# A change to a kernel

A Trainium2 kernel in raw Bass. Each change is traced through the code before it is run; then its result is given, and at the end why.

## The inputs

From the reference program:

~~~python
D_MODEL = 1024
BATCH = 1
SEQ = 128
DEPTH = 2
DEC_BATCH = 1
DEC_SEQ = 512
PAST_LEN = 128
GRID_W = 64
ATT_HEADS = 8
ATT_QK_DIM = 64
ATT_V_DIM = 2 * ATT_QK_DIM
ATT_QK_WIDTH = ATT_HEADS * 2 * ATT_QK_DIM
ATT_WIDTH = ATT_HEADS * ATT_V_DIM
ROPE_BASE = 10000.0
ROPE_AXIS_DIM = ATT_QK_DIM // 2
Q_BLOCK = 128
CONV_WIDTH = D_MODEL
CONV_K = 3
REC_HEADS = 8
REC_DK = 128
REC_DV = D_MODEL // REC_HEADS
REC_KW = REC_HEADS * REC_DK
REC_WIDTH = REC_HEADS * REC_DV
REC_CHUNK = 32
N_BRANCH = 3
PEER_HEADS = 8
PEER_N_KEYS = 128
PEER_N_EXPERTS = PEER_N_KEYS * PEER_N_KEYS
PEER_KEY_DIM = 256
PEER_HALF = PEER_KEY_DIM // 2
PEER_TOPK = 16
PEER_BLOCK = 128
LN_EPS = 1e-5
DEEPNORM_ALPHA = (2 * DEPTH) ** 0.25
DEEPNORM_BETA = (8 * DEPTH) ** -0.25
IN_SIZES = (ATT_QK_WIDTH, ATT_QK_WIDTH, ATT_WIDTH,
            CONV_WIDTH, CONV_WIDTH, CONV_WIDTH,
            REC_KW, REC_KW, REC_KW, REC_WIDTH, REC_WIDTH,
            N_BRANCH * D_MODEL)
W_IN_COLS = sum(IN_SIZES)
~~~

The reference program's inputs, by name, type and shape:

~~~text
x_prompt: float32 [1, 128, 1024]
x_sample: float32 [1, 512, 1024]
c: float32 [1, 1024]
cache_attn_k: float32 [1, 2, 128, 8, 128]
cache_attn_v: float32 [1, 2, 128, 8, 128]
state_hgrn: float32 [1, 2, 2, 8, 128, 128]
c_ctx: float32 [1024]
mod_w: float32 [2, 1024, 6144]
mod_b: float32 [2, 6144]
w_in: float32 [2, 1024, 14336]
attn_lambda: float32 [2, 4, 64]
attn_subln: float32 [2, 128]
conv_w: float32 [2, 3, 1024]
conv_b: float32 [2, 1024]
rec_lb: float32 [2, 2, 1024]
rec_norm: float32 [2, 128]
w_branch: float32 [2, 3, 1024, 1024]
w_out: float32 [2, 1024, 1024]
ln_g: float32 [2, 2, 1024]
ln_b: float32 [2, 2, 1024]
peer_wq: float32 [2, 1024, 2048]
peer_keys: float32 [2, 8, 2, 128, 128]
peer_u: float32 [2, 16384, 1024]
peer_v: float32 [2, 16384, 1024]
~~~

## The kernel

This version passes the check below. Parts that the changes do not touch are left out, as marked.

~~~python
import math
from contextlib import ExitStack, contextmanager
import numpy as np
import concourse.bass as bass
from concourse import mybir
F32 = mybir.dt.float32
F32R = mybir.dt.float32r
U32 = mybir.dt.uint32
ALU = mybir.AluOpType
ACT = mybir.ActivationFunctionType
AX = mybir.AxisListType
P = 128
D = 1024
KT = D // P
DEPTH = 2
LAT = 512
CTX = 128
TOK = LAT + CTX
NB = TOK // P
CHUNK = 512
HALF = CHUNK // 2
HEADS = 8
QK = 64
SCALE = QK ** -0.5
LEVELS = 7
EXPERTS = 128 * 128
PH = 8
TOPK = 16
EPS = 1e-5
ALPHA = (2 * DEPTH) ** 0.25
# ... lines 31 to 36 left out
class Steps:
    def __init__(self, eng, sem, base=0):
        self.eng, self.sem, self.base, self.n = eng, sem, base, 0
    def mark(self, ins):
        self.n += 1
        ins.then_inc(self.sem, 1)
        return self.base + self.n
    def __call__(self, ins):
        self.eng.wait_ge(self.sem, self.mark(ins))
@contextmanager
def stage(nc, *names):
    with ExitStack() as ctx:
        sems = [ctx.enter_context(nc.semaphore(n)) for n in names]
        nums = sorted(s.num for s in sems)
        starts = [n for n in nums if n - 1 not in nums]
        ends = [n + 1 for n in nums if n + 1 not in nums]
        with nc.Block(no_gpsimd_drain=True) as block:
            yield block, sems
        for a, b in zip(starts, ends):
            nc.all_engine_barrier(sems_to_clear=range(a, b))
class Job:
    def __init__(self, weights, act_split, channel_major, engine, evac, after_on=None, after=None, after_all=False):
        self.weights, self.act_split, self.channel_major = weights, act_split, channel_major
        self.engine, self.evac, self.after_on, self.after, self.after_all = engine, evac, after_on, after, after_all
# ... lines 61 to 63 left out
        self.rows, self.out_split, self.column, self.ident = rows, out_split, column, ident
        self.tiles = NB
class Beside:
# ... lines 67 to 71 left out
    def vector_first(self, dve, step):
        pass
    def scalar_first(self, act):
        pass
# ... lines 76 to 81 stand in the diff
    def finish(self, sp):
        pass
def bank_pair(ps):
# ... lines 85 to 87 left out
def low_part(nc, low, full, high):
    return nc.vector.tensor_tensor(low, full, high.bitcast(F32), ALU.subtract)
def projections(nc, name, jobs, ring, beside=None, then=None):
    beside = beside or Beside()
# ... lines 92 to 94 left out
    for r, (job, e) in enumerate(runs):
# ... lines 96 to 101 left out
    with ExitStack() as ctx:
        psum = [ctx.enter_context(nc.psum_tensor(f"{name}_ps{i}", [P, 1024], F32)) for i in range(4)]
        w_high = [ctx.enter_context(nc.sbuf_tensor(f"{name}_wh{i}", [P, KT, HALF], F32R)) for i in range(2)]
        w_low = [ctx.enter_context(nc.sbuf_tensor(f"{name}_wl{i}", [P, KT, HALF], F32R)) for i in range(2)]
        with stage(nc, f"{name}_w0", f"{name}_w1", f"{name}_tile", f"{name}_free0", f"{name}_free1",
# ... lines 107 to 127 left out
            def _(sp):
                beside.load(sp)
                for c, job in enumerate(weighted[1:], 1):
                    if c >= 2:
                        sp.wait_ge(low_done, splits(2 * (c - 2) + 1))
                    sp.dma_start(ring[c % 2][:], job.weights).then_inc(w_loaded[c % 2], 16)
                beside.finish(sp)
                if then is not None:
                    assert len(weighted) % 2 == 0
                    sp.wait_ge(low_done, splits(2 * (len(weighted) - 2) + 1))
                    sp.dma_start(ring[0][:], then).then_inc(next_in, 16)
                    sp.wait_ge(next_in, 16)
# ... lines 140 to 216 left out
            def _(dve):
# ... lines 218 to 225 left out
                for r, (job, e) in enumerate(runs):
                    if isinstance(job, Turn):
                        for t, b in tiles_of(r):
                            at = slice(b * P, (b + 1) * P)
                            dve.wait_ge(turn_high, turns_to[r] + b + 1)
                            nc.vector.scalar_tensor_tensor(job.out_split[1][:, :, at], eight(psum[t % 4]), job.column,
                                                           job.out_split[0][:, :, at].bitcast(F32), ALU.mult, ALU.subtract).then_inc(slot_free[t % 4], 1)
                        continue
                    for t, m in tiles_of(r):
# ... lines 235 to 241 stand in the diff
                        dve.wait_ge(tile_done, done_through[r])
                        split(half_of[r] + 2)
                beside.vector_last(dve)
            @block.gpsimd
            def _(pool):
                beside.prepare(pool)
                step = Steps(pool, pool_steps)
                for t, (r, m) in enumerate(tiles):
                    job, e = runs[r]
                    if isinstance(job, Job) and job.after_on == "gpsimd":
# ... lines 252 to 257 stand in the diff
def mod_weights(T, l, i):
    return T["mod_w"][l, i].rearrange("a p k n -> (a p) k n")
def mod_bias(T, l, i, n=1):
    return T["mod_b"][l, i:i + n].rearrange("a i p n -> p (a i) n")
def mod_store(eng, T, l, i, pieces, stored, n=1):
    rows = T["mod_rows"][l, :, CHUNK * i:CHUNK * (i + n)].rearrange("a q (i g n) -> g (a q) i n", g=MOD_GROUPS, n=P)
    for g in range(MOD_GROUPS):
        eng.dma_start(rows[g], pieces[32 * g:32 * g + 2]).then_inc(stored, 16)
def mod_row(T, l, cond, part):
    return T["mod_rows"][bass.ds(l, 1), cond, part * D:(part + 1) * D].to_broadcast([P, D])
# ... lines 268 to 272 left out
def begin(nc, T, h_split, ident, ring, main, room):
    high, low = h_split
    with ExitStack() as ctx:
        def sb(name, shape, dt=F32):
            return ctx.enter_context(nc.sbuf_tensor(name, shape, dt))
        lb_in, rows = sb("lb_in", [2, DEPTH, D]), sb("lb_out", [2, DEPTH, 2, D])
        top, total, sel = sb("lb_top", [2, 1, D]), sb("lb_total", [2, D]), sb("lb_sel", [2, DEPTH])
        cond, csilu = sb("mod_cond", [P, KT, 2]), sb("mod_csilu", [P, KT, 32])
        pieces = sb("mod_pieces", [P, FIRST_CHUNKS, P])
        more = sb("mod_w", [P, KT, CHUNK])
        flat = [t[:].rearrange("p k t -> p (k t)") for t in (main, room[0], room[1])]
        xb = [flat[0][:, b * D:(b + 1) * D] for b in range(NB)]
        vec = flat[1][:, 0:4 * D].rearrange("p (c j n) -> p c j n", c=2, j=2)
        bufs = [ring[0][:], ring[1][:], flat[2][:, 0:KT * CHUNK].rearrange("p (k n) -> p k n", k=KT), more[:]]
        ps_mod = ctx.enter_context(nc.psum_tensor("mod_ps", [P, FIRST_CHUNKS * P], F32))
        psum = [ctx.enter_context(nc.psum_tensor(f"mt_ps{i}", [P, D], F32)) for i in range(2)]
# ... lines 289 to 323 left out
            def _(pool):
                nc.gpsimd.memset(csilu[:], 0.0).then_inc(zeroed, 1)
            @block.scalar
            def _(act):
                act.wait_ge(zeroed, 1)
                act.wait_ge(cond_in, 16)
                act.activation(csilu[:, :, 0:2], cond[:], ACT.Silu).then_inc(silu_done, 1)
                act.wait_ge(dve_steps, 2)
                act.activation(lb_in[:], lb_in[:], ACT.Exp).then_inc(exped, 1)
                for b in range(NB):
                    act.wait_ge(transposed, b + 1)
                    act.activation(high[:, :, b * P:(b + 1) * P],
                                   psum[b % 2][:].rearrange("p (k t) -> p k t", k=KT), ACT.Copy).then_inc(high_done, 1)
            @block.tensor
            def _(pe):
                pe.wait_ge(silu_done, 1)
                for i in range(FIRST_CHUNKS):
                    pe.wait_ge(w_loaded[i], 16)
                    mod_multiply(nc, ps_mod[:, i * P:(i + 1) * P], csilu, bufs[i]).then_inc(tile_done, 1)
                pe.wait_ge(copied, 16)
                for b in range(NB):
                    pe.wait_ge(modulated, b + 1)
                    if b >= 2:
                        pe.wait_ge(low_done, b - 1)
                    for k in range(KT):
                        last = nc.tensor.transpose(psum[b % 2][:, k * P:(k + 1) * P], xb[b][:, k * P:(k + 1) * P], ident[:])
                    last.then_inc(transposed, 1)
# ... lines 351 to 381 left out
def merge_jobs(nc, l, T, branch, h_split, branch_split, sig, merged_t, merged_split=None):
    first = branch == 2
# ... lines 384 to 400 left out
    products = [Job(T["w_branch"][bass.ds(l, 1), branch, c].rearrange("a p k n -> (a p) k n"), branch_split, True,
                    "vector", product(c)) for c in range(2)]
# ... lines 403 to 410 left out
        self.nc, self.taps, self.weights, self.u = nc, taps, weights, u
# ... lines 412 to 422 left out
        out_split = [ctx.enter_context(nc.sbuf_tensor(f"conv_out_{part}", [P, KT, TOK], F32R)) for part in ("high", "low")]
        beside = ConvBeside(nc, cw, T["conv"][bass.ds(l, 1)].rearrange("a p k n -> (a p) k n"), u)
# ... lines 425 to 456 left out
        gates, products = merge_jobs(nc, l, T, 1, h_split, out_split, u[:, :, 0:TOK], merged_t)
# ... lines 458 to 462 left out
        def sb(name, shape):
            return ctx.enter_context(nc.sbuf_tensor(name, shape, F32))
# ... lines 465 to 482 left out
        def sb(name, shape):
            return ctx.enter_context(nc.sbuf_tensor(name, shape, F32))
# ... lines 485 to 583 left out
                def turn(n):
                    pe.wait_ge(mixed, n + 1)
                    if n:
                        pe.wait_ge(pt_ready, n)
                    for kb in range(width(n) // P):
                        last = nc.tensor.transpose(ps_t[:, kb * P:(kb + 1) * P], prob[n % 2][:, 0, kb * P:(kb + 1) * P], ident[:])
                    last.then_inc(transposed, 1)
# ... lines 591 to 705 left out
class NormBeside(Beside):
    names = ("column", "ms", "root", "ready")
    def __init__(self, nc, ctx, name, o_tok, scratch, weight, factor):
        def sb(n, shape):
            return ctx.enter_context(nc.sbuf_tensor(f"{name}_{n}", shape, F32))
        self.nc, self.o_tok, self.scratch, self.weight, self.factor = nc, o_tok, scratch, weight, factor
# ... lines 712 to 721 left out
        V, ms_done, root_done = self.nc.vector, self.S[1], self.S[2]
# ... lines 723 to 744 left out
class ScanHead:
    def __init__(self, ctx, nc, d):
        def sb(name, shape, dt=F32):
            return ctx.enter_context(nc.sbuf_tensor(f"scan{d}_{name}", shape, dt))
# ... lines 749 to 755 left out
        self.nc, self.T, self.d, self.lb, self.rows, self.kk, self.head = nc, T, d, lb, rows, kk, head
        self.first, self.n_halves = kk[:, block, 0:D // 2], halves
        self.spare = [kk[:, b, D // 2:D] for b in (0, 1, 2)]
    def load(self, sp):
        T, d, head = self.T, self.d, self.head
# ... lines 761 to 793 left out
def recurrent_branch(nc, l, T, h_split, q_t, o_tok, kk, ring, ident):
    with ExitStack() as ctx:
# ... lines 796 to 804 left out
        for d, first in enumerate((RFF, RFB)):
            with ExitStack() as bounds:
                head = ScanHead(bounds, nc, d)
                loop = bounds.enter_context(ExitStack())
                lb = loop.enter_context(nc.sbuf_tensor(f"rec_bounds{d}", [P, 2, D], F32))
# ... lines 810 to 830 left out
def recurrent_out(nc, l, T, h_split, o_tok, sig, merged_t, ring, ident):
    with ExitStack() as ctx:
        branch_split = [ctx.enter_context(nc.sbuf_tensor(f"rec_out_{part}", [P, KT, TOK], F32R)) for part in ("high", "low")]
        gate = merged_t[:].rearrange("p k t -> p (k t)").rearrange("p (b n) -> p b n", b=NB)
        beside = NormBeside(nc, ctx, "recm", o_tok, sig.rearrange("p k t -> p (k t)")[:, 0:D],
# ... lines 836 to 840 left out
        def times_gate(c):
            def after(step, m, half):
# ... lines 843 to 847 left out
                if h == HEADS - 1:
                    last.then_inc(beside.ready, 1)
            return after
        jobs = [Job(w_in(T, l, RG + c), h_split, False, "scalar", gated(c), "vector", times_gate(c)) for c in range(2)]
        gates, products = merge_jobs(nc, l, T, 2, h_split, branch_split, sig, merged_t)
# ... lines 853 to 872 stand in the diff
        beside = MixerEnd(nc, ctx, "attm", o_tok, scratch, T["subln"][bass.ds(l, 1), :].rearrange("a p -> p a"),
# ... lines 874 to 891 stand in the diff
    W = G * P
    UNITS, GROUPS = NB * HEADS, NB * HEADS // G
# ... lines 894 to 902 left out
    with ExitStack() as ctx:
        def sb(name, shape, dt=F32):
            return ctx.enter_context(nc.sbuf_tensor(f"scan{d}_{name}", shape, dt))
# ... lines 906 to 915 left out
        weights = [sb(f"w{j}", [P, 2 * P]) for j in range(2)]
        decay = sb("decay", [P, 8])
        ps_d = [ctx.enter_context(nc.psum_tensor(f"scan{d}_ps_d{j}", [P, 1024], F32)) for j in range(2)]
        ps_a = ctx.enter_context(nc.psum_tensor(f"scan{d}_ps_a", [P, 1024], F32))
        ps_o = [ctx.enter_context(nc.psum_tensor(f"scan{d}_ps_o{j}", [P, 512], F32)) for j in range(2)]
        def cols(t, h, n=1):
# ... lines 922 to 942 left out
        with stage(nc, "sc_in", "sc_gate", "sc_ln", "sc_high", "sc_low", "sc_span", "sc_exped", "sc_turned", "sc_kdec",
# ... lines 944 to 963 left out
                def turn(g):
                    x = turn_item(g)
                    ps = ps_d[x % 2]
                    if g:
                        pe.wait_ge(low_done, g)
                        pe.wait_ge(rest_ready, g)
                    if x >= 2:
                        pe.wait_ge(exped, x - 1)
                    for m, lfp in enumerate((lf_high, lf_low)):
                        nc.tensor.matmul(ps[:, 0:W], suffix[:], lfp[g % 2][:], start=m == 0, stop=m == 1)
                    for h in range(G):
                        last = nc.tensor.transpose(ps[:, 512 + h * P:512 + (h + 1) * P], cols(group(kk, g), h), ident[:])
                    last.then_inc(spans, 1)
# ... lines 977 to 1050 left out
            def _(pool):
                for g in range(1, GROUPS):
                    if g >= 2:
                        pool.wait_ge(low_done, g - 1)
                    nc.gpsimd.tensor_scalar(lf[:], group(kk, g), TINY, None, ALU.max).then_inc(gate_ready, 1)
                    pool.wait_ge(gate_ready, g)
                    nc.gpsimd.tensor_scalar(group(kk, g), group(kk, g), -1.0, 1.0, ALU.mult, ALU.add).then_inc(rest_ready, 1)
# ... lines 1058 to 1107 left out
            def _(dve):
                step = Steps(dve, dve_steps)
                V = nc.vector
                def low(g):
                    dve.wait_ge(high_done, g)
                    low_part(nc, lf_low[g % 2][:], lf[:], lf_high[g % 2][:]).then_inc(low_done, 1)
# ... lines 1114 to 1168 left out
                for q in range(PAIRS):
# ... lines 1170 to 1177 left out
                    if q:
                        carry(q - 1)
# ... lines 1180 to 1254 stand in the diff
            return ctx.enter_context(nc.sbuf_tensor(name, shape, dt))
        U_SLOTS = V_SLOTS = DIAGS = 8
        u_row, v_row = ([room[:].rearrange("p k n -> p (k n)")[:, s * D:(s + 1) * D] for room in rooms for s in range(4)] for rooms in (ring, early))
        used = [0, 0]
        def carve(i, *shape):
            size = math.prod(shape)
# ... lines 1261 to 1267 stand in the diff
        hit = carve(1, 2, TOPK * TOPK).rearrange("p a (i j) -> p a i j", i=TOPK)
        w_high, w_low = ([sb(f"ex_{n}{j}", [P, KT, HALF], F32R) for j in range(2)] for n in ("wh", "wl"))
# ... lines 1270 to 1277 left out
        top_f = sb("ex_topf", [P, 2, TOPK])
        best, pos = sb("ex_best", [P, TOPK]), sb("ex_pos", [P, TOPK], U32)
# ... lines 1280 to 1289 stand in the diff
        ps_q = ctx.enter_context(nc.psum_tensor("ex_ps_q", [P, 2, 2 * P], F32))
        ps_s = ctx.enter_context(nc.psum_tensor("ex_ps_s", [P, 512], F32))
        ps_h = ctx.enter_context(nc.psum_tensor("ex_ps_h", [P, D], F32))
# ... lines 1293 to 1296 left out
            h, b = where(n)
            return 3 * h + b // 2
# ... lines 1299 to 1333 stand in the diff
                for cond in range(2):
                    for j in range(2):
                        sp.dma_start(vec[:, cond, j, :], mod_row(T, l + 1, cond, j)).then_inc(vec_in, 16)
                for b in range(NB):
                    sp.wait_ge(x_done, b + 1)
# ... lines 1339 to 1341 left out
            def _(pool):
# ... lines 1343 to 1363 left out
            def _(dve):
                V = nc.vector
                def choose(n):
# ... lines 1367 to 1401 left out
                    step(V.tensor_reduce(num[:], hit[:], AX.X, ALU.add))
                    step(V.scalar_tensor_tensor(num[:, 0], num[:, 0], float(P), num[:, 1], ALU.mult, ALU.add))
                    V.tensor_scalar(index[n % 4][:], num[:, 0], base[:, bass.ds(l, 1)], None, ALU.add).then_inc(routed, 1)
# ... lines 1405 to 1429 stand in the diff
                    V.tensor_scalar(mv[:, b, 1:2], mv[:, b, 1:2], EPS, None, ALU.add).then_inc(var_done, 1)
                def inverse(part, b0, b1):
                    dve.wait_ge(root_done, part + 1)
                    tail(V.reciprocal(root[:, b0:b1], root[:, b0:b1]))
                def normalised(b):
                    x, h, cond = x_tok[:, b, :], h_new[:, b, :], b // (NB - 1)
                    tail(V.scalar_tensor_tensor(x, x, mv[:, b, 0:1], gb[:, 0, :], ALU.subtract, ALU.mult))
                    V.scalar_tensor_tensor(x, x, root[:, b:b + 1], gb[:, 1, :], ALU.mult, ALU.add).then_inc(x_done, 1)
                    dve.wait_ge(x_done, b + 1)
                    tail(V.tensor_tensor(h, x, vec[:, cond, 1, :], ALU.mult))
                    V.tensor_tensor(h, h, vec[:, cond, 0, :], ALU.add).then_inc(h_done, 1)
                def new_low_of(b):
# ... lines 1442 to 1452 stand in the diff
                    for s in range(TOPK):
                        row = u_row[s % U_SLOTS]
                        dve.wait_ge(u_in[s % U_SLOTS], (l * units + n) * 32 + 16 * (s // U_SLOTS + 1))
                        V.tensor_tensor_reduce(out=row, in0=row, in1=ps_h[:], scale=1.0, scalar=0.0, op0=ALU.mult,
                                               op1=ALU.add, accum_out=dot[n % 2][:, s:s + 1]).then_inc(u_used, 1)
                    dve.wait_ge(gelu_done, n + 1)
# ... lines 1459 to 1509 stand in the diff
                    act.activation(soft[n % 2][:], centred[n % 4][:], ACT.Exp, accum_out=total[n % 2][:])
                    act.wait_ge(u_used, TOPK * (n + 1))
# ... lines 1512 to 1520 stand in the diff
                            act.wait_ge(v_used, TOPK * n + s + 1 - DIAGS)
                        act.activation(diag[s % DIAGS], ident[:], ACT.Copy, scale=wgt[n % 2][:, s:s + 1]).then_inc(diag_ready, 1)
                        if s == TOPK // 2 - 2:
                            if n and n + LEAD < units and where(n + LEAD)[1] % 2 == 0:
                                turn(n + LEAD)
# ... lines 1526 to 1538 stand in the diff
                    h, b = where(n)
                    width = 2 * P if b < NB - 1 else P
                    job = query_job(n)
                    pe.wait_ge(low_done, h + 1)
# ... lines 1543 to 1561 left out
                def sums(n, s):
                    pe.wait_ge(v_in[s % V_SLOTS], (l * units + n) * 32 + 16 * (s // V_SLOTS + 1))
                    pe.wait_ge(diag_ready, TOPK * n + s + 1)
# ... lines 1565 to 1576 stand in the diff
                    for s in range(TOPK):
                        if s == 2 and n and n + LEAD < units and where(n + LEAD)[1] % 2 == 0:
# ... lines 1579 to 1596 left out
def trunk(nc, T, depth=DEPTH, stop=None):
    with ExitStack() as ctx:
        def sb(name, shape, dt=F32):
            return ctx.enter_context(nc.sbuf_tensor(name, shape, dt))
        ident = sb("ident", [P, P])
        main = sb("main", [P, KT, TOK])
# ... lines 1603 to 1608 stand in the diff
            return flat(t).rearrange("p (b n) -> p b n", b=NB)
        def by_channel(t):
            return flat(t).rearrange("p (k t) -> p k t", k=KT)
        y_tok = by_token(main)
        u_in = [ctx.enter_context(nc.semaphore(f"u_in{s}")) for s in range(TOPK // 2)]
        v_in = [ctx.enter_context(nc.semaphore(f"v_in{s}")) for s in range(TOPK // 2)]
        middle = token_rows(T["x_rows"])
        def rows(b):
            return T["y_sample"][b * P:(b + 1) * P, :] if b < NB - 1 else T["y_prompt"]
        begin(nc, T, h_split, ident, ring, main, rooms)
        with nc.Fori(0, depth) as l:
            recurrent_branch(nc, l, T, h_split, main, by_token(rooms[0]), by_token(rooms[1]), ring, ident)
# ... lines 1621 to 1633 stand in the diff
    levels = np.zeros((2, P, LEVELS + 1, P), np.float32)
    mask = np.zeros((2, P, LEVELS + 1, P), np.float32)
    s, t = np.meshgrid(np.arange(P), np.arange(P), indexing="ij")
    for a in range(LEVELS):
        half = 1 << a
# ... lines 1639 to 1651 left out
    half, quarter = QK // 2, QK // 4
# ... lines 1653 to 1716 left out
~~~

## The check

Each version is built for the chip and then run in the instruction-level simulator with its race detector on. The run must end, and the outputs must be finite and agree with the reference within bounds. A version can fail by a data race, a semaphore race, a deadlock, NaN or inf, wrong values, a read of memory that it has not written, or a refusal by the build. The simulator fills memory that was never written with NaN and refuses most reads of bytes that still belong to an earlier tile.

## Change 1, to the kernel above

~~~diff
--- before.py
+++ after.py
@@ -76,6 +76,8 @@
     def scalar_after_half(self, act, i):
         pass
     def vector_last(self, dve):
+        pass
+    def pool_last(self, pool, step):
         pass
     def pool_after_tile(self, pool, step, t):
         pass
@@ -235,7 +237,7 @@
                         if job.engine == "vector":
                             dve.wait_ge(tile_done, t + 1)
                             empty(dve, job, e, t, m, steps).then_inc(slot_free[t % 4], 1)
-                        elif job.after_on == "vector":
+                        if job.after_on == "vector":
                             dve.wait_ge(slot_free[t % 4], t // 4 + 1)
                             job.after(steps, m, e)
                     if half_of[r] + 2 < n_halves:
@@ -252,6 +254,7 @@
                         pool.wait_ge(slot_free[t % 4], t // 4 + 1)
                         job.after(step, m, e)
                     beside.pool_after_tile(pool, step, t)
+                beside.pool_last(pool, step)
 MOD_CHUNKS = 6 * D // CHUNK
 MOD_GROUPS = 4
 FIRST_CHUNKS = 2 * D // CHUNK
@@ -853,20 +856,39 @@
         turn = Turn(o_tok, branch_split, beside.column[:, 0:1], ident)
         projections(nc, "recm", jobs + [gates[0], turn, gates[1]] + products, ring, beside, w_in(T, l, ZC))
 class MixerEnd(AttentionBeside):
-    names = (*NormBeside.names, "gate", "residual")
-    def load_last(self, gate, gate_rows, turn, residual, x_rows, products):
+    names = (*NormBeside.names, "gate", "residual", "gb", "vec", "raw")
+    def load_last(self, gate, gate_rows, turn, residual, x_rows, products, spare, gb_rows, vec, vec_rows, raw, raw_rows):
         self.gate, self.gate_rows, self.turn = gate, gate_rows, turn
         self.residual, self.x_rows, self.products = residual, x_rows, products
+        self.spare, self.gb_rows, self.vec, self.vec_rows, self.raw, self.raw_rows = spare, gb_rows, vec, vec_rows, raw, raw_rows
     def finish(self, sp):
-        gate_in, done = self.S[4:6]
+        gate_in, x_in, gb_in, vec_in, raw_in = self.S[4:9]
         sp.wait_ge(self.tile_done, self.through(self.turn)[1])
         for cond in range(2):
             sp.dma_start(self.gate[:, cond, :], self.gate_rows(cond)).then_inc(gate_in, 16)
+        for j in range(2):
+            sp.dma_start(self.spare[:, j, :], self.gb_rows(j)).then_inc(gb_in, 16)
         self.all_empty(sp, self.through(self.products)[0])
         for b in range(NB):
-            sp.dma_start(self.residual[:, b, :], self.x_rows(b)).then_inc(done, 16)
-        sp.wait_ge(done, 16 * NB)
-def attention_out(nc, l, T, h_split, o_tok, sig, merged_t, y_tok, x_tok, rows, ring, ident):
+            sp.dma_start(self.residual[:, b, :], self.x_rows(b)).then_inc(x_in, 16)
+        sp.wait_ge(self.low_done, self.split_of(4))
+        for cond in range(2):
+            for j in range(2):
+                sp.dma_start(self.vec[:, cond, j, :], self.vec_rows(cond, j)).then_inc(vec_in, 16)
+        sp.wait_ge(self.low_done, self.split_of(5))
+        sp.dma_start(self.raw, self.raw_rows).then_inc(raw_in, 16)
+        sp.wait_ge(raw_in, 16)
+    def pool_last(self, pool, step):
+        gb_in, vec_in = self.S[6:8]
+        P_, vec, spare = self.nc.gpsimd, self.vec, self.spare
+        pool.wait_ge(gb_in, 32)
+        pool.wait_ge(vec_in, 64)
+        step(P_.tensor_scalar(vec[:, :, 1, :], vec[:, :, 1, :], 1.0, None, ALU.add))
+        for cond in range(2):
+            step(P_.tensor_tensor(spare[:, 2, :], spare[:, 1, :], vec[:, cond, 1, :], ALU.mult))
+            step(P_.tensor_tensor(vec[:, cond, 0, :], vec[:, cond, 0, :], spare[:, 2, :], ALU.add))
+            step(P_.tensor_tensor(vec[:, cond, 1, :], vec[:, cond, 1, :], spare[:, 0, :], ALU.mult))
+def attention_out(nc, l, T, h_split, o_tok, sig, merged_t, x_tok, norm, rows, ring, ident):
     with ExitStack() as ctx:
         branch_split = [ctx.enter_context(nc.sbuf_tensor(f"att_out_{part}", [P, KT, TOK], F32R)) for part in ("high", "low")]
         scratch = sig[:, KT // 2:, :].rearrange("p k t -> p (k t)")[:, 0:D]
@@ -874,18 +896,39 @@
                           T["lam_keep"][bass.ds(l, 1)].rearrange("a p n -> (a p) n"))
         gates, products = merge_jobs(nc, l, T, 0, h_split, branch_split, sig, merged_t, h_split)
         turn = Turn(o_tok, branch_split, beside.column[:, 0:1], ident)
-        gate = o_tok[:, 0:2, :]
+        gate, spare = o_tok[:, 0:2, :], o_tok[:, 2:NB, :]
+        stats, mv = norm
         def evac(c):
             def f(eng, ps, m, step, half):
                 cols = half_cols(c, half)
-                if c == 0 and half == 0 and m == 0:
-                    eng.wait_ge(beside.S[4], 32)
-                return nc.vector.tensor_tensor(y_tok[:, m, cols], ps[:, 0:HALF], gate[:, m // (NB - 1), cols], ALU.mult)
+                if c == 0 and half == 0:
+                    if m == 0:
+                        eng.wait_ge(beside.S[4], 32)
+                    eng.wait_ge(beside.S[5], 16 * (m + 1))
+                step(nc.vector.tensor_tensor(ps[:, 0:HALF], ps[:, 0:HALF], gate[:, m // (NB - 1), cols], ALU.mult))
+                x = x_tok[:, m, cols]
+                return nc.vector.scalar_tensor_tensor(x, x, ALPHA, ps[:, 0:HALF], ALU.mult, ALU.add)
+            return f
+        def statistics(c):
+            def f(step, m, half):
+                if half == 0:
+                    return
+                step(nc.vector.bn_stats(stats[:, m, 6 * c:6 * c + 6], x_tok[:, m, c * CHUNK:(c + 1) * CHUNK]))
+                if c == 1:
+                    step(nc.vector.bn_aggr(mv[:, m, :], stats[:, m, :]))
+                    step(nc.vector.tensor_scalar(mv[:, m, 1:2], mv[:, m, 1:2], EPS, None, ALU.add))
             return f
         out = [Job(T["w_out"][bass.ds(l, 1), c].rearrange("a p k n -> (a p) k n"), h_split, False, "vector", evac(c),
-                   after_all=c == 0) for c in range(2)]
-        beside.load_last(gate, lambda cond: mod_row(T, l, cond, 2), turn, x_tok, rows, products[1])
+                   "vector", statistics(c), after_all=c == 0) for c in range(2)]
+        first = ring[1][:].rearrange("p k n -> p (k n)")[:, 0:KT * HALF].rearrange("p (k n) -> p k n", k=KT)
+        beside.load_last(gate, lambda cond: mod_row(T, l, cond, 2), turn, x_tok, rows, products[1],
+                         spare, lambda j: T[("ln_g", "ln_b")[j]][bass.ds(l, 1), 0, :].to_broadcast([P, D]),
+                         mod_rows_of(ring[0]), lambda cond, j: mod_row(T, l, cond, 3 + j), first, query_weights(T, l, 0))
         projections(nc, "attm", [gates[0], turn, gates[1]] + products + out, ring, beside)
+def mod_rows_of(t):
+    return t[:].rearrange("p k n -> p (k n)").rearrange("p (c j n) -> p c j n", c=2, j=2)
+def query_weights(T, l, h):
+    return T["peer_wq"][bass.ds(l, 1), h // 2].rearrange("a p k n -> (a p) k n")[:, :, (h % 2) * HALF:(h % 2 + 1) * HALF]
 def scan(nc, l, T, d, q_t, i_tok, kk, o_tok, ring, ident, then, head):
     blocks = list(range(NB)) if d == 0 else list(range(NB - 1, -1, -1))
     G = HEADS // 2
@@ -1180,75 +1223,7 @@
                     if q + 1 < PAIRS:
                         carrying(q + 1)
                 carry(PAIRS - 1)
-def first_norm(nc, l, T, y_tok, x_tok, gb, h_tok, h_split, x_to, ident):
-    high, low = h_split
-    with ExitStack() as ctx:
-        def sb(n, shape):
-            return ctx.enter_context(nc.sbuf_tensor(f"ln1_{n}", shape, F32))
-        vec = sb("vec", [P, 2, 2, D])
-        stats, mv, root = sb("stats", [P, NB, 12]), sb("mv", [P, NB, 2]), sb("root", [P, NB])
-        psum = [ctx.enter_context(nc.psum_tensor(f"ln1_ps{i}", [P, D], F32)) for i in range(2)]
-        with stage(nc, "ln1_vec", "ln1_dve", "ln1_var", "ln1_rt", "ln1_xd", "ln1_hd", "ln1_out", "ln1_tp", "ln1_high", "ln1_low") as (block, sems):
-            vec_in, dve_steps, var_done, root_done, x_done, h_done, stored, transposed, high_done, low_done = sems
-            @block.sync
-            def _(sp):
-                for cond in range(2):
-                    for j in range(2):
-                        sp.dma_start(vec[:, cond, j, :], mod_row(T, l, cond, 3 + j)).then_inc(vec_in, 16)
-                for j, row in enumerate(("ln_g", "ln_b")):
-                    sp.dma_start(gb[:, j, :], T[row][bass.ds(l, 1), 0, :].to_broadcast([P, D])).then_inc(vec_in, 16)
-            @block.tensor
-            def _(pe):
-                def turn(b):
-                    pe.wait_ge(h_done, b + 1)
-                    if b >= 2:
-                        pe.wait_ge(low_done, b - 1)
-                    for k in range(KT):
-                        last = nc.tensor.transpose(psum[b % 2][:, k * P:(k + 1) * P], h_tok[:, b, k * P:(k + 1) * P], ident[:])
-                    last.then_inc(transposed, 1)
-                for b in range(NB):
-                    turn(b)
-            @block.scalar
-            def _(act):
-                act.wait_ge(var_done, 1)
-                act.activation(root[:], mv[:, :, 1], ACT.Sqrt).then_inc(root_done, 1)
-                for b in range(NB):
-                    act.wait_ge(x_done, b + 1)
-                    act.dma_start(x_to(b), x_tok[:, b, :]).then_inc(stored, 16)
-                    act.wait_ge(transposed, b + 1)
-                    act.activation(high[:, :, b * P:(b + 1) * P], psum[b % 2][:].rearrange("p (k t) -> p k t", k=KT),
-                                   ACT.Copy).then_inc(high_done, 1)
-                act.wait_ge(stored, 16 * NB)
-            @block.vector
-            def _(dve):
-                step = Steps(dve, dve_steps)
-                V = nc.vector
-                def low_of(b):
-                    cols = slice(b * P, (b + 1) * P)
-                    dve.wait_ge(high_done, b + 1)
-                    low_part(nc, low[:, :, cols], psum[b % 2][:].rearrange("p (k t) -> p k t", k=KT), high[:, :, cols]).then_inc(low_done, 1)
-                for b in range(NB):
-                    x = x_tok[:, b, :]
-                    step(V.scalar_tensor_tensor(x, x, ALPHA, y_tok[:, b, :], ALU.mult, ALU.add))
-                    for half in range(2):
-                        step(V.bn_stats(stats[:, b, 6 * half:6 * half + 6], x_tok[:, b, half * 512:(half + 1) * 512]))
-                    step(V.bn_aggr(mv[:, b, :], stats[:, b, :]))
-                V.tensor_scalar(mv[:, :, 1], mv[:, :, 1], EPS, None, ALU.add).then_inc(var_done, 1)
-                dve.wait_ge(vec_in, 96)
-                step(V.tensor_scalar(vec[:, :, 1, :], vec[:, :, 1, :], 1.0, None, ALU.add))
-                dve.wait_ge(root_done, 1)
-                step(V.reciprocal(root[:], root[:]))
-                for b in range(NB):
-                    x, h, cond = x_tok[:, b, :], h_tok[:, b, :], b // (NB - 1)
-                    step(V.scalar_tensor_tensor(x, x, mv[:, b, 0:1], gb[:, 0, :], ALU.subtract, ALU.mult))
-                    V.scalar_tensor_tensor(x, x, root[:, b:b + 1], gb[:, 1, :], ALU.mult, ALU.add).then_inc(x_done, 1)
-                    dve.wait_ge(x_done, b + 1)
-                    step(V.tensor_tensor(h, x, vec[:, cond, 1, :], ALU.mult))
-                    V.tensor_tensor(h, h, vec[:, cond, 0, :], ALU.add).then_inc(h_done, 1)
-                    if b:
-                        low_of(b - 1)
-                low_of(NB - 1)
-def experts(nc, l, T, h_split, h_tok, y_tok, early, small, ident, u_in, v_in, ring, x_from, x_to, w_next):
+def experts(nc, l, T, h_split, h_tok, y_tok, r_tok, norm, early, small, ident, u_in, v_in, ring, middle, x_to, w_next):
     units = NB * PH
     with ExitStack() as ctx:
         def sb(name, shape, dt=F32):
@@ -1261,7 +1236,9 @@
             piece = small[i][:, used[i]:used[i] + size]
             used[i] += size
             return piece if len(shape) == 1 else piece.rearrange("p (a n) -> p a n", a=shape[0])
-        raw, keys = carve(0, KT, HALF), carve(0, 2 * PH, P)
+        keys, raw = carve(0, 2 * PH, P), carve(0, KT, HALF)
+        raw_first = ring[1][:].rearrange("p k n -> p (k n)")[:, 0:KT * HALF].rearrange("p (k n) -> p k n", k=KT)
+        n_tok = y_tok
         q_t = [carve(0, 2, 2 * P) for _ in range(2)]
         diag = [carve(1, P) for _ in range(DIAGS)]
         lists, cand = carve(1, 2, P), carve(1, TOPK * TOPK)
@@ -1280,10 +1257,11 @@
         part_u, part_f = sb("ex_partu", [P, 2, TOPK], U32), sb("ex_partf", [P, 2, TOPK])
         num = sb("ex_num", [P, 2, TOPK])
         iota, base = sb("ex_iota", [P, TOPK]), sb("ex_base", [P, DEPTH])
-        stats, mv, root = sb("ex_stats", [P, NB, 12]), sb("ex_mv", [P, NB, 2]), sb("ex_root", [P, NB])
+        (stats, mv), root = norm, sb("ex_root", [P, NB])
         x_tok = h_tok
-        gate, gb = (small[0][:, i * 2 * D:(i + 1) * 2 * D].rearrange("p (a n) -> p a n", a=2) for i in range(2))
-        vec = ring[1][:].rearrange("p k n -> p (k n)").rearrange("p (c j n) -> p c j n", c=2, j=2)
+        gb, gate = (small[0][:, i * 2 * D:(i + 1) * 2 * D].rearrange("p (a n) -> p a n", a=2) for i in range(2))
+        g_first, b_first = small[0][:, 4 * D:5 * D], small[1][:, D:2 * D]
+        vec_first, vec = mod_rows_of(ring[0]), mod_rows_of(ring[1])
         h_new = y_tok
         FIRST = (PH - 1) * NB
         ps_y = [ctx.enter_context(nc.psum_tensor(f"ex_ps_y{j}", [P, D], F32)) for j in range(2)]
@@ -1299,35 +1277,47 @@
         with stage(nc, "ex_in", "ex_wraw", "ex_high", "ex_low", "ex_asked", "ex_turned", "ex_scored", "ex_udone", "ex_vdone", "ex_gelu",
                    "ex_wgt", "ex_diagd", "ex_yout", "ex_going", "ex_dve", "ex_routed", "ex_recip", "ex_picking", "ex_listed", "ex_rows",
                    "ex_xin", "ex_gatein", "ex_gbin", "ex_vecin", "ex_tail", "ex_var", "ex_root", "ex_xdone", "ex_hdone", "ex_tp", "ex_nhigh",
-                   "ex_nlow", "ex_stored") as (block, sems):
+                   "ex_nlow", "ex_stored", "ex_hroot", "ex_head", "ex_n", "ex_h", "ex_htp", "ex_hhigh", "ex_hlow",
+                   "ex_kept", "ex_gfirst") as (block, sems):
             (loaded, raw_in, high_done, low_done, asked, turned, scored, u_used, v_used, gelu_done,
              w_ready, diag_ready, y_out, going, dve_steps, routed, recip_done, picking, listed, rows_ready,
-             x_in, gate_in, gb_in, vec_in, tail_steps, var_done, root_done, x_done, h_done, transposed, new_high, new_low, stored) = sems
+             x_in, gate_in, gb_in, vec_in, tail_steps, var_done, root_done, x_done, h_done, transposed, new_high, new_low, stored,
+             head_root, head_steps, n_done, n_scaled, h_turned, h_high, h_low, kept, first_gb) = sems
+            head_psum = ps_y
             new_psum = [ps_h, ps_y[(units - 2) % 2]]
             @block.sync
             def _(sp):
                 def weights(h):
-                    if h:
-                        sp.wait_ge(low_done, h)
-                    sp.dma_start(raw, T["peer_wq"][bass.ds(l, 1), h // 2].rearrange("a p k n -> (a p) k n")[
-                        :, :, (h % 2) * HALF:(h % 2 + 1) * HALF]).then_inc(raw_in, 16)
-                weights(0)
-                sp.dma_start(keys, T["peer_keys"][bass.ds(l, 1)].rearrange("a p s n -> (a p) s n")).then_inc(loaded, 16)
+                    sp.wait_ge(low_done, h)
+                    sp.dma_start(raw, query_weights(T, l, h)).then_inc(raw_in, 16)
                 sp.dma_start(iota[:], T["iota"]).then_inc(loaded, 16)
                 sp.dma_start(base[:], T["base"]).then_inc(loaded, 16)
+                sp.wait_ge(n_done, 2)
+                sp.dma_start(keys, T["peer_keys"][bass.ds(l, 1)].rearrange("a p s n -> (a p) s n")).then_inc(loaded, 16)
+                for b in range(NB):
+                    sp.wait_ge(n_done, b + 1)
+                    sp.dma_start(middle(b), n_tok[:, b, :]).then_inc(kept, 16)
                 for h in range(1, PH):
                     weights(h)
+                sp.wait_ge(kept, 16 * NB)
                 sp.wait_ge(low_done, PH)
                 for cond in range(2):
                     sp.dma_start(gate[:, cond, :], mod_row(T, l, cond, 5)).then_inc(gate_in, 16)
-                for b in range(NB):
+                def residual_in(b):
                     sp.wait_ge(rows_ready, FIRST + b + 1)
                     if b:
                         sp.wait_ge(x_in, 16 * b)
-                    sp.dma_start(x_tok[:, b, :], x_from(b)).then_inc(x_in, 16)
+                    sp.dma_start(x_tok[:, b, :], middle(b)).then_inc(x_in, 16)
+                for b in range(3):
+                    residual_in(b)
                 sp.wait_ge(scored, units)
+                sp.dma_start(g_first, T["ln_g"][bass.ds(l, 1), 0, :].to_broadcast([P, D])).then_inc(first_gb, 16)
+                sp.wait_ge(routed, units)
+                sp.dma_start(b_first, T["ln_b"][bass.ds(l, 1), 0, :].to_broadcast([P, D])).then_inc(first_gb, 16)
                 for j, row in enumerate(("ln_g", "ln_b")):
                     sp.dma_start(gb[:, j, :], T[row][bass.ds(l, 1), 1, :].to_broadcast([P, D])).then_inc(gb_in, 16)
+                for b in range(3, NB):
+                    residual_in(b)
                 sp.wait_ge(u_used, TOPK * units - U_SLOTS // 2)
                 sp.dma_start(ring[0][:], w_next).then_inc(stored, 16)
                 sp.wait_ge(u_used, TOPK * units)
@@ -1405,25 +1395,43 @@
                     assert step.n == CHOICE_STEPS, step.n
                 def low(h):
                     dve.wait_ge(high_done, h + 1)
-                    low_part(nc, w_low[h % 2][:], raw, w_high[h % 2][:]).then_inc(low_done, 1)
+                    low_part(nc, w_low[h % 2][:], raw if h else raw_first, w_high[h % 2][:]).then_inc(low_done, 1)
+                head = Steps(dve, head_steps)
+                def centre(b):
+                    V.tensor_scalar(n_tok[:, b, :], r_tok[:, b, :], mv[:, b, 0:1], root[:, b:b + 1], ALU.subtract, ALU.mult).then_inc(n_done, 1)
+                def scaled(b):
+                    h, cond = h_tok[:, b, :], b // (NB - 1)
+                    dve.wait_ge(n_done, b + 1)
+                    head(V.tensor_tensor(h, n_tok[:, b, :], vec_first[:, cond, 1, :], ALU.mult))
+                    V.tensor_tensor(h, h, vec_first[:, cond, 0, :], ALU.add).then_inc(n_scaled, 1)
+                def head_low_of(b):
+                    cols = slice(b * P, (b + 1) * P)
+                    dve.wait_ge(h_high, b + 1)
+                    low_part(nc, h_split[1][:, :, cols], head_psum[b % 2][:].rearrange("p (k t) -> p k t", k=KT), h_split[0][:, :, cols]).then_inc(h_low, 1)
                 def gather_sum(n):
                     h, b = where(n)
                     dve.wait_ge(v_used, TOPK * (n + 1))
+                    if n == 0:
+                        dve.wait_ge(kept, 16 * NB)
                     if h == 0:
                         V.tensor_copy(y_tok[:, b, :], ps_y[n % 2][:]).then_inc(y_out, 1)
                     else:
                         V.tensor_tensor(y_tok[:, b, :], y_tok[:, b, :], ps_y[n % 2][:], ALU.add).then_inc(y_out, 1)
                 tail = Steps(dve, tail_steps)
+                def again(b):
+                    x = x_tok[:, b, :]
+                    if b == 0:
+                        dve.wait_ge(first_gb, 32)
+                    dve.wait_ge(x_in, 16 * (b + 1))
+                    tail(V.tensor_tensor(x, x, g_first, ALU.mult))
+                    tail(V.tensor_tensor(x, x, b_first, ALU.add))
                 def residual(b):
-                    x, ps = x_tok[:, b, :], ps_y[(FIRST + b) % 2][:]
+                    x, y = x_tok[:, b, :], y_tok[:, b, :]
                     if b == 0:
                         dve.wait_ge(gate_in, 32)
-                    dve.wait_ge(v_used, TOPK * (FIRST + b + 1))
-                    tail(V.tensor_tensor(ps, ps, y_tok[:, b, :], ALU.add))
-                    tail(V.tensor_tensor(ps, ps, gate[:, b // (NB - 1), :], ALU.mult))
-                    dve.wait_ge(x_in, 16 * (b + 1))
-                    V.scalar_tensor_tensor(x, x, ALPHA, ps, ALU.mult, ALU.add).then_inc(y_out, 1)
                     dve.wait_ge(y_out, FIRST + b + 1)
+                    tail(V.tensor_tensor(y, y, gate[:, b // (NB - 1), :], ALU.mult))
+                    tail(V.scalar_tensor_tensor(x, x, ALPHA, y, ALU.mult, ALU.add))
                     for half in range(2):
                         tail(V.bn_stats(stats[:, b, 6 * half:6 * half + 6], x_tok[:, b, half * 512:(half + 1) * 512]))
                     tail(V.bn_aggr(mv[:, b, :], stats[:, b, :]))
@@ -1442,11 +1450,25 @@
                     cols = slice(b * P, (b + 1) * P)
                     dve.wait_ge(new_high, b + 1)
                     low_part(nc, h_split[1][:, :, cols], new_psum[b % 2][:].rearrange("p (k t) -> p k t", k=KT), h_split[0][:, :, cols]).then_inc(new_low, 1)
+                dve.wait_ge(head_root, 1)
+                head(V.reciprocal(root[:], root[:]))
+                for b in range(2):
+                    centre(b)
+                    scaled(b)
+                centre(2)
                 low(0)
+                head_low_of(0)
+                head_low_of(1)
+                centre(3)
+                centre(4)
+                scaled(2)
+                scaled(3)
                 dve.wait_ge(loaded, 48)
                 choose(0)
-                low(1)
+                head_low_of(2)
+                head_low_of(3)
                 choose(1)
+                scaled(4)
                 for n in range(units):
                     h, b = where(n)
                     dve.wait_ge(rows_ready, n + 1)
@@ -1459,51 +1481,76 @@
                     V.reciprocal(total[n % 2][:], total[n % 2][:]).then_inc(recip_done, 1)
                     dve.wait_ge(recip_done, n + 1)
                     V.scalar_tensor_tensor(wgt[n % 2][:], act_v[n % 2][:], total[n % 2][:], soft[n % 2][:], ALU.mult, ALU.mult).then_inc(w_ready, 1)
+                    if n == 0:
+                        head_low_of(4)
+                        low(1)
                     if n + 2 < units:
                         choose(n + 2)
-                    if n > FIRST:
-                        residual(n - 1 - FIRST)
-                    elif n:
+                    if n:
                         gather_sum(n - 1)
+                    if n == units - 2:
+                        for c in range(3):
+                            again(c)
+                            residual(c)
+                    if n == units - 1:
+                        again(3)
+                        residual(3)
                     if b == NB - 1 and h + 2 < PH:
                         low(h + 2)
+                again(NB - 1)
                 dve.wait_ge(u_used, TOPK * units)
                 dve.wait_ge(vec_in, 64)
                 tail(V.tensor_scalar(vec[:, :, 1, :], vec[:, :, 1, :], 1.0, None, ALU.add))
                 dve.wait_ge(gb_in, 32)
-                inverse(0, 0, 3)
+                inverse(0, 0, 4)
                 for b in range(3):
                     normalised(b)
+                gather_sum(units - 1)
                 residual(4)
                 new_low_of(0)
-                inverse(1, 3, 5)
                 normalised(3)
                 new_low_of(1)
+                inverse(1, 4, 5)
                 normalised(4)
                 for b in range(2, NB):
                     new_low_of(b)
             @block.scalar
             def _(act):
                 def high(h):
-                    act.wait_ge(raw_in, 16 * (h + 1))
+                    if h:
+                        act.wait_ge(raw_in, 16 * h)
                     if h >= 2:
                         act.wait_ge(asked, 3 * (h - 1))
-                    act.activation(w_high[h % 2][:], raw, ACT.Copy).then_inc(high_done, 1)
+                    act.activation(w_high[h % 2][:], raw if h else raw_first, ACT.Copy).then_inc(high_done, 1)
                 def turn(n):
                     job = query_job(n)
                     b = where(n)[1]
                     width = 2 * P if b < NB - 1 else P
                     act.wait_ge(asked, job + 1)
+                    if n == 0:
+                        act.wait_ge(n_done, NB)
                     if n >= 5:
                         act.wait_ge(scored, n - 3 if b < NB - 1 else n - 2)
                     act.activation(q_t[job % 2][:, :, 0:width], ps_q[:, :, 0:width], ACT.Copy).then_inc(turned, 1)
                 def rows_of(n):
+                    if n < NB:
+                        act.wait_ge(n_scaled, n + 1)
                     act.activation(ps_h[:], h_tok[:, where(n)[1], :], ACT.Copy).then_inc(rows_ready, 1)
+                def head_high_of(b):
+                    act.wait_ge(h_turned, b + 1)
+                    act.activation(h_split[0][:, :, b * P:(b + 1) * P], head_psum[b % 2][:].rearrange("p (k t) -> p k t", k=KT),
+                                   ACT.Copy).then_inc(h_high, 1)
+                act.activation(root[:], mv[:, :, 1], ACT.Sqrt).then_inc(head_root, 1)
                 high(0)
+                head_high_of(0)
+                head_high_of(1)
                 rows_of(0)
                 turn(0)
+                head_high_of(2)
+                head_high_of(3)
+                turn(2)
+                head_high_of(4)
                 high(1)
-                turn(2)
                 for n in range(units):
                     h, b = where(n)
                     act.wait_ge(routed, n + 1)
@@ -1512,9 +1559,6 @@
                     act.activation(act_v[n % 2][:], dot[n % 2][:], ACT.Gelu).then_inc(gelu_done, 1)
                     if n + 1 < units:
                         rows_of(n + 1)
-                    else:
-                        act.wait_ge(var_done, 3)
-                        act.activation(root[:, 0:3], mv[:, 0:3, 1], ACT.Sqrt).then_inc(root_done, 1)
                     act.wait_ge(w_ready, n + 1)
                     for s in range(TOPK):
                         if TOPK * n + s >= DIAGS:
@@ -1526,13 +1570,16 @@
                         if s == TOPK // 2:
                             if b == 2 and h + 2 < PH:
                                 high(h + 2)
+                            if n == units - 1:
+                                act.wait_ge(var_done, 4)
+                                act.activation(root[:, 0:4], mv[:, 0:4, 1], ACT.Sqrt).then_inc(root_done, 1)
                 for b in range(NB):
                     act.wait_ge(transposed, b + 1)
                     act.activation(h_split[0][:, :, b * P:(b + 1) * P], new_psum[b % 2][:].rearrange("p (k t) -> p k t", k=KT),
                                    ACT.Copy).then_inc(new_high, 1)
                     if b == 0:
                         act.wait_ge(var_done, 5)
-                        act.activation(root[:, 3:5], mv[:, 3:5, 1], ACT.Sqrt).then_inc(root_done, 1)
+                        act.activation(root[:, 4:5], mv[:, 4:5, 1], ACT.Sqrt).then_inc(root_done, 1)
             @block.tensor
             def _(pe):
                 def ask(n):
@@ -1565,12 +1612,27 @@
                     for c in (0, 512):
                         last = nc.tensor.matmul(ps_y[n % 2][:, c:c + 512], diag[s % DIAGS], v_row[s % V_SLOTS][:, c:c + 512], start=s == 0, stop=s == TOPK - 1)
                     last.then_inc(v_used, 1)
+                def head_turn(b):
+                    pe.wait_ge(n_scaled, b + 1)
+                    if b >= 2:
+                        pe.wait_ge(h_low, b - 1)
+                    for k in range(KT):
+                        last = nc.tensor.transpose(head_psum[b % 2][:, k * P:(k + 1) * P], h_tok[:, b, k * P:(k + 1) * P], ident[:])
+                    last.then_inc(h_turned, 1)
+                head_turn(0)
+                head_turn(1)
+                pe.wait_ge(h_low, 2)
                 ask(0)
+                head_turn(2)
+                head_turn(3)
                 pe.wait_ge(loaded, 48)
                 score(0)
                 score(1)
+                pe.wait_ge(h_low, 4)
                 ask(2)
                 score(2)
+                head_turn(4)
+                pe.wait_ge(h_low, 5)
                 for n in range(units):
                     if n >= 2:
                         pe.wait_ge(y_out, n - 1)
@@ -1603,6 +1665,7 @@
         rooms = [sb(f"room{i}", [P, KT, PAD]) for i in range(2)]
         h_split = [sb(f"h_{part}", [P, KT, TOK], F32R) for part in ("high", "low")]
         ring = [sb(f"ring{i}", [P, KT, CHUNK]) for i in range(2)]
+        norm = sb("norm_stats", [P, NB, 12]), sb("norm_mv", [P, NB, 2])
         def flat(t):
             return t[:].rearrange("p k t -> p (k t)")[:, 0:KT * TOK]
         def by_token(t):
@@ -1621,13 +1684,11 @@
             recurrent_out(nc, l, T, h_split, by_token(rooms[0]), by_channel(rooms[1]), main, ring, ident)
             conv_branch(nc, l, T, h_split, rooms[0], rooms[1], main, ring)
             attention(nc, l, T, h_split, by_token(rooms[0]), by_token(rooms[1]), ring, ident)
-            attention_out(nc, l, T, h_split, by_token(rooms[0]), by_channel(rooms[1]), main, y_tok, by_token(rooms[1]), rows, ring, ident)
+            attention_out(nc, l, T, h_split, by_token(rooms[0]), by_channel(rooms[1]), main, by_token(rooms[1]), norm, rows, ring, ident)
             with ExitStack() as peer:
                 early = [peer.enter_context(nc.sbuf_tensor(f"early{i}", [P, KT, CHUNK], F32)) for i in range(2)]
                 small = peer.enter_context(nc.sbuf_tensor("peer_small", [P, 2 * D], F32))
-                gb = small[:].rearrange("p (a n) -> p a n", a=2)
-                first_norm(nc, l, T, y_tok, by_token(rooms[1]), gb, by_token(rooms[0]), h_split, middle, ident)
-                experts(nc, l, T, h_split, by_token(rooms[0]), y_tok, early, (flat(rooms[1]), small), ident, u_in, v_in, ring, middle, rows,
+                experts(nc, l, T, h_split, by_token(rooms[0]), y_tok, by_token(rooms[1]), norm, early, (flat(rooms[1]), small), ident, u_in, v_in, ring, middle, rows,
                         T["w_first"][bass.ds(l + 1, 1)].rearrange("a p k n -> (a p) k n"))
 def constants():
     eye = np.eye(P, dtype=np.float32)
~~~

### Trace

1. Hunks in order.
   - `Beside.pool_last` is added.
   - `elif job.after_on == "vector"` becomes `if`.
   - `pool_last` is called once, after the pool loop.
   - `MixerEnd` gains `gb`, `vec` and `raw` semaphores. It loads norm rows into `spare`, modulation rows into `ring[0]` and query weights into `ring[1]`.
   - `attention_out` fuses the residual and the statistics.
   - `first_norm` is deleted.
   - `experts` re-carves `small[0]`, adds nine semaphores and does the normalisation at its head, with `head_psum = ps_y`. Its tail gains `again`.
   - `trunk` adds `norm` and drops `gb`.

2. The `if` hunk. A vector job with an `after` now runs it behind `dve.wait_ge(slot_free[t % 4], t // 4 + 1)`. Tile t is the (t//4+1)-th use of its slot, so its own `empty` satisfies the wait. For `out`, that wait also completes the write to `x_tok` before `bn_stats`. Half 0 takes the same wait, so both halves have landed when half 1 takes statistics. The wait closes this.

3. Fused residual. For c=0, half=0, row m waits `S[5] >= 16*(m+1)`. Could five `x_in` DMAs on one semaphore fill the count for an earlier row? The skill's DMA page warns of exactly that: with several DMAs in flight on one semaphore, the count does not say which one landed. `finish` issues all NB of them without waiting in between: 16 at m=0 could be a mixture. On HWDGE a `[128, 1024]` row uses k=16, so each increment belongs to one engine, and a fast engine could post for row 1 before a slow one posts for row 0. This suspicion stays open, and whether the checker flags it is judged at the end.

4. Arithmetic. `mv` variance gets EPS, ACT takes the square root, DVE the reciprocal, and `centre` gives n=(x-mean)*rstd. `pool_last` forms vec1=1+s, then vec0=shift+b(1+s), then vec1=g(1+s). `scaled` gives n*g(1+s)+b(1+s)+shift. `middle` stores n and `again` forms n*g+b. The values agree with the removed `first_norm`.

5. `small[0]` has 5120 floats: keys 0..2047, raw 2048..4095, `q_t` 4096..5119. It overlays `r_tok` rows 0-1, 2-3 and 4. Keys wait `n_done >= 2`. `weights(1)` is issued after SP has waited `n_done` 5 and then `low_done` 1. The first `q_t` write waits `n_done >= NB`. All three overlays close. In the tail, `g_first` over `q_t` waits `scored` 40, and `b_first` at `small[1]` 1024..2047 (lists, cand, hit) waits `routed` 40. `routed` is incremented after `hit` was reduced. `gate` over raw waits `low_done` 8, and `gb` over keys follows `scored` 40.

6. Progress at the head.
   - ACT: `high(0)`, head highs 0 and 1, `turn(0)`. PE turns blocks 0 and 1, waits `h_low` 2, asks, then turns 2 and 3.
   - DVE does `low(0)`, head lows 0 and 1, centres 3 and 4, and scales 2 and 3, so `n_done` 5 arrives for `turn(0)`. PE scores 0 and `choose(0)` proceeds.
   - Head highs 2 and 3 precede `turn(2)`. `ask(2)` waits `h_low` 4. `head_turn(4)` waits `n_scaled` 5, after `choose(1)`.
   - PE's wait for `h_low` 5 is met in unit 0 after `w_ready`. ACT reaches `gelu_done` 1 without PE, since it needs only `high(1)`, the gathers and `u_used` 16.
   No cycle appears in the printed lines.

7. Progress at the tail, FIRST=35. At n=38, `residual(2)` needs `y_out` 38, just supplied by `gather_sum(37)`. `again(0)` needs `first_gb` 32, so `routed` 40; `choose(39)` ran at n=37. At n=39, `var_done` reaches 4 through `residual(3)`, and ACT's mid-unit wait needs only sums of unit 38. `root[4:5]` follows `residual(4)`, which DVE issues ahead of `new_low_of(0)`. It ends.

8. Lifetime of `vec_first`. `vec_first = mod_rows_of(ring[0])` covers 4096 floats: rows (cond,j) = (0,0),(0,1),(1,0),(1,1). `u_row` is `[... for room in rooms for s in range(4)]` over `ring`, so `u_row[0..3]` are exactly those four rows, and `u_row[4..7]` are `ring[1]`. `raw_first` sits in `u_row[4]` and `u_row[5]`. `low(0)` reads it before `choose(0)`, and `high(0)` before that, so the gathers, which need indices from `choose(0)`, come later.

9. Do all reads of `vec_first` come before the first gathers? Blocks 0..3 use cond 0: `scaled(2)` and `scaled(3)` are issued ahead of `choose(0)`. Block 4 has cond 4//4=1 and reads `u_row[2]` and `u_row[3]`. The DVE order is `choose(0)`, head lows 2 and 3, `choose(1)`, then `scaled(4)`. `choose(0)` ends with `index[0]` and `.then_inc(routed, 1)`. Unit 0's indices are then complete, and the gathers for slots 0..7 have no earlier user to wait for. `scaled(4)` comes a whole `choose` later.

10. Is there a line making the gathers wait for `scaled(4)`? Its signals are `n_scaled` 5, then `h_turned` 5 and `h_low` 5. The printed waiters on `n_scaled` are ACT `rows_of` and PE `head_turn`. The pool body of `experts` is left out and unchanged by the diff, and `n_scaled`, `h_turned` and `h_low` are new names, so it cannot wait on them. An indirect wait would need an older semaphore raised after `scaled(4)`. `rows_ready` 1 needs `n_scaled` only up to 2, and `routed` 2 comes from `choose(1)`, still ahead of `scaled(4)`. `u_used` is first raised after it, but the first gathers, for slots 0..7, have no earlier user to wait for. `scored` 3 follows `ask(2)`, which waits only `h_low` 4. None of these signals orders the gather DMA after the read: the DMA writes `u_row[2]` and `u_row[3]` while DVE may be reading the cond 1 vectors.

11. Remaining places. `head_psum` = `ps_y`: block 4's `ps_y[0]` is read by `head_low_of(4)` before `h_low` 5, and PE starts sums after that. `y_tok` as `n_tok`: `gather_sum(0)` waits `kept` 80. `spare` is loaded after the turn has read `o_tok`. `ring[0]` and `ring[1]` loads in `finish` wait on `low_done`; `split_of` lies in lines left out. Pool operands are all SBUF, none in PSUM, so their memory is legal.

12. Forecast. The riskiest access is the read of `vec_first[:, 1]` in `scaled(4)`, against the unit 0 gather into `ring[0]`. Nothing visible orders the pair. The shared `x_in` count is a second, lesser hazard of step 3. A data race is expected first; stale or overwritten modulation values for the context block would be its consequence.

Verdict before the run: it fails with a data race (chance of passing: 17 in 100).

### Result

The version failed with a semaphore race.

~~~text
SemaphoreRace: DVE (I-17969) waits for semaphore $167 attm_residual >= 16, which can be met by SP (I-16384) (incremented it to 16) and also by SP (I-16388) (incremented it to 80): on hardware the wait may pass after either.
~~~

## Trying a fix

Step 3 left this open: `evac` waits for 16 on `attm_residual`, while `finish` issues all five row loads unspaced. SP's I-16384 is named at 16 and I-16388 at 80. Waiting out earlier rows before each load orders its increments after those counted, as `residual_in` does.

~~~diff
--- before.py
+++ after.py
@@ -871,4 +871,6 @@
         self.all_empty(sp, self.through(self.products)[0])
         for b in range(NB):
+            if b:
+                sp.wait_ge(x_in, 16 * b)
             sp.dma_start(self.residual[:, b, :], self.x_rows(b)).then_inc(x_in, 16)
         sp.wait_ge(self.low_done, self.split_of(4))
~~~

Each load now starts after the counts 16 through 64 have landed in turn, so a wait for 16 * (m + 1) names its row. The loads need nothing from the waiting DVE, so no cycle arises. Gate, norm and modulation loads are waited for at full counts. The weight is on a second fault: steps 9 and 10 show `scaled(4)` reading `ring[0]` while unit 0's gathers likely write it. Chance of passing: 8 in 100.

The patched version failed with a data race.

~~~text
RaceCondition: Single-core race (core 0)
READ(ring0) without proper synchronization with prior op WRITE(ring0) that updates u_in3 to 16, but this READ only waited on u_in3 >= 0. The prior op is SDMA packets on SWDGE queue 0 (qPoolDynamic) engines 0,1,2,3,4,5,6,7,8,9,10,11,12,13,14,15 (#3 on engine 0).
Prior Instruction I-18346 :  PL DMACopy out=[dt.float32@ring0_set+3072:[[4096, 128], [1, 1024]]] in=[dt.float32@in_peer_u_set:[[1024, 32768], [1, 1024]], dt.uint32@ex_index0_set+3:[[16, 128], [1, 1]], R[Pool_last_index_18344]] queue=qPoolDynamic mode=Copy oob_is_err=True cce_op=AluOpType.bypass single_packet=False ant_dge_precooked=False  update:S[u_in3]+=16
[cut]
~~~

### A second try, on top of the first

The run shows the semaphore race gone and a second fault, which it hid. The message, cut after I-18346's details, names PL's gather as the prior write: `ring0_set+3072`, 1024 floats, with indices from `ex_index0`, raising `u_in3` to 16. That is `u_row[3]`, and also `vec_first[:, 1, 1, :]`. The change issues `choose(0)`, whose last instruction raises `routed`, before `scaled(4)`. Block 4 has `cond` 4 // 4 = 1, so `scaled(4)` reads `u_row[3]` and then `u_row[2]` with no wait that orders it against the gathers. One repair places both reads ahead of `routed` 1, on which the gathers likely wait. Moving `scaled(4)` to directly after `scaled(3)` does so without a new semaphore; `centre(4)` already precedes it.

~~~diff
--- before.py
+++ after.py
@@ -1466,4 +1466,5 @@
                 scaled(2)
                 scaled(3)
+                scaled(4)
                 dve.wait_ge(loaded, 48)
                 choose(0)
@@ -1471,5 +1472,4 @@
                 head_low_of(3)
                 choose(1)
-                scaled(4)
                 for n in range(units):
                     h, b = where(n)
~~~

All five blocks now read `vec_first` before DVE raises `routed` 1, so every gather that needs those indices follows the reads. `n_scaled` still reaches 5 in block order, only earlier, and `head_turn(4)` keeps its waits, so no cycle appears. `low(0)` already read `raw_first` ahead of `choose(0)`. What remains is a third fault in the tail or in left-out lines, since neither run is known to have got that far. Chance of passing: 76 in 100.

The patched version passed the check.

The run confirms that both faults are gone under the check and met no third, though the patched version was not run on a chip. The moved `scaled(4)` adds no wait. The added `sp.wait_ge(x_in, 16 * b)` orders more than needed: the row loads no longer overlap, which one semaphore per row would keep. That the gathers wait on `routed` is a guess at left-out lines.

## Why change 1 failed

A wait for part of the total of several DMAs on one semaphore is safe only if every increment it did not count is ordered after the wait or after the increments it did count. Nothing ordered the increments of rows 1 to 4 so; the message names the first and the last of the five loads. Before the change one semaphore also counted the rows, but the only wait was for `16 * NB`.

The second rule: a buffer may be refilled only after its last reader. `first_norm` kept its modulation rows in its own `vec`, outside `ring`.

The trace in hindsight. Step 3 found the first fault and left it open, and step 12 ranked it "a second, lesser hazard". What was not checked is whether any line orders row 1's increments after those that the wait for 16 counts. None does, while the changed `residual_in` shows the guarded form: `if b: sp.wait_ge(x_in, 16 * b)` before the next DMA. The fault comes earlier in the program than `experts`, so it should have ranked first.

Steps 9 and 10 hold for the second fault: the run after the first patch stopped on a read of `ring0` against the gather into it. The printed part of that message does not name the reader; that it is `scaled(4)` is borne out by the version with `scaled(4)` ahead of `choose(0)`, which passes.

Step 6 is wrong that ACT reaches `gelu_done` 1 without PE. ACT issues `head_high_of(4)` first, which waits for PE's `head_turn(4)`, and its wait for `routed` 1 needs PE's `score(0)`. Both stand before PE's wait for `h_low` 5, so the step's conclusion that no cycle appears still holds.

To carry over. When a change replaces one wait for the full total of several DMAs by waits at partial counts, check that every increment a wait does not count is ordered after that wait or after the increments it counts. One semaphore per DMA, or issuing each DMA only after the one before has landed, gives this. When it places data in a buffer that later DMAs refill, such as gathers, check that the last read is ordered before they start.
